# A change to a kernel

A Trainium2 kernel in raw Bass. Each change is traced through the code before it is run; then its result is given, and at the end why.

## The inputs

From the reference program:

~~~python
D_MODEL = 1024
BATCH = 1
SEQ = 512
DEPTH = 1
NSA_HEADS = 8
NSA_KV_GROUPS = 2
NSA_HEAD_DIM = 64
CMP_LEN = 32
CMP_STRIDE = 16
CMP_HIDDEN = 256
SEL_BLOCK = 64
SEL_TOPK = 16
WINDOW = 512
MLA_HEADS = 8
MLA_NOPE = 64
MLA_ROPE = 32
MLA_V = 64
MLA_Q_RANK = 384
MLA_KV_RANK = 256
ROPE_THETA = 10000.0
D_FF = 4 * D_MODEL
Q_BLOCK = 128
EPS = 1e-6
FORCE_BONUS = 1000.0
NSA_HG = NSA_HEADS // NSA_KV_GROUPS
NSA_Q_DIM = NSA_HEADS * NSA_HEAD_DIM
NSA_KV_DIM = NSA_KV_GROUPS * NSA_HEAD_DIM
IN_SPLITS = (NSA_Q_DIM, NSA_KV_DIM, NSA_KV_DIM, NSA_KV_DIM, NSA_KV_DIM, NSA_KV_DIM, NSA_KV_DIM,
             3 * NSA_HEADS, MLA_Q_RANK, MLA_KV_RANK, MLA_ROPE, D_MODEL, D_MODEL)
IN_DIM = sum(IN_SPLITS)
MIX_WIDTH = D_MODEL
M_HEADS = 4
M_HEAD_DIM = (MIX_WIDTH // 2) // M_HEADS
M_WIDTH = M_HEADS * M_HEAD_DIM
CONV_WIDTH = 4
CHUNK = 64
D_HEADS = 4
D_HEAD_DIM = (MIX_WIDTH // 2) // (2 * D_HEADS)
D_WIDTH = D_HEADS * 2 * D_HEAD_DIM
P_HEADS = 8
N_KEYS = 128
P_TOPK = 16
def setup_inputs(seed=0):
    out = dict(first_inputs(seed))
    for name, value in second_inputs(seed + 1).items():
        if name != "x":
            out[name + "_2"] = value
    return out
def setup_inputs(seed=0):
    import zlib
    import numpy as np
    out = dict(_drawn_inputs(seed))
    spreads = {}
    factors = {'b_ada': 3.286,
     'g_mix': 4.855,
     'pe_ck': 8.0,
     'w_ck1': 2.669,
     'pe_cv': 6.224,
     'g_cq': 8.0,
     'g_ckv': 8.0,
     'ada_b_2': 3.416,
     'norm1_g_2': 8.0,
     'conv_b_2': 25.184,
     'mlstm_norm_g_2': 8.0,
     'lambda_q1_2': 3.866,
     'lambda_k1_2': 3.61,
     'lambda_q2_2': 4.738,
     'lambda_k2_2': 4.072,
     'diff_norm_g_2': 8.0,
     'norm2_g_2': 8.0,
     'peer_w_query_2': 3.432,
     'peer_sub_keys_2': 3.425,
     'peer_u_2': 3.867,
     'peer_v_2': 3.453,
     'final_g_2': 8.416}
    for name, (base, spread) in spreads.items():
        noise = np.random.default_rng([zlib.crc32(name.encode()), seed]).standard_normal(out[name].shape)
        drawn = base * np.exp(spread * noise) if base else spread * noise
        out[name] = __import__('jax').numpy.asarray(drawn.astype(out[name].dtype))
    for name, factor in factors.items():
        out[name] = (out[name] * factor).astype(out[name].dtype)
    return out
~~~

## The kernel

This version passes the check below. Parts that the changes do not touch are left out, as marked.

~~~python
from contextlib import ExitStack
import numpy as np
import concourse.bass as bass
from concourse import mybir
ALU = mybir.AluOpType
ACT = mybir.ActivationFunctionType
AXX = mybir.AxisListType.X
F32 = mybir.dt.float32
U32 = mybir.dt.uint32
P = 128
D = 1024
S = 512
T = S // P
# ... lines 14 to 48 left out
for _n in range(NPICK):
    _s = slot_of(_n)
    PREVIOUS[_n] = _seen.get(_s)
    TURN[_n] = 0 if PREVIOUS[_n] is None else TURN[PREVIOUS[_n]] + 1
    _seen[_s] = _n
    PE_BEFORE[_n + 1] = PE_BEFORE[_n] + on_pe(_n)
    DVE_BEFORE[_n + 1] = DVE_BEFORE[_n] + (not on_pe(_n))
# ... lines 56 to 62 stand in the diff
]
BLOCK0, MM0, EV0, MM_THROUGH = {}, {}, {}, []
_b = _m = _e = 0
for _name, _blocks in STREAM:
    BLOCK0[_name], MM0[_name], EV0[_name] = _b, _m, _e
    for _mm, _ev in _blocks:
        _b, _m, _e = _b + 1, _m + _mm, _e + _ev
# ... lines 70 to 79 left out
CONSTS = [("ident", 128), ("mask", 512), ("rope", 512), ("sel", 512), ("iota", 16), ("quad", 4)]
# ... lines 81 to 92 left out
def build(nc, ap, out):
    with ExitStack() as ctx:
        def sb(name, shape, dt=F32):
            return ctx.enter_context(nc.sbuf_tensor(name, shape, dt))
        def sem(name):
            return ctx.enter_context(nc.semaphore(name))
# ... lines 99 to 112 left out
        arena = sb("arena", [P, ARENA])
        def area(kib, *dims, parts=P):
            n = int(np.prod(dims))
            o = int(kib * 256)
            assert o + n <= ARENA, (kib, dims)
            a = arena[0:parts, o:o + n]
            if len(dims) == 2:
                return a.rearrange("p (a b) -> p a b", a=dims[0])
            if len(dims) == 3:
                return a.rearrange("p (a b c) -> p a b c", a=dims[0], b=dims[1])
            return a
        def prow(name, a=0, b=None, rows=slice(0, P)):
            w = dict(PARAMS)[name]
            return prm[rows, PCOL[name] + a:PCOL[name] + (w if b is None else b)]
        def const(name, rows=slice(0, P)):
            return cst[rows, CCOL[name]:CCOL[name] + dict(CONSTS)[name]]
        ident = const("ident")
        mask = const("mask")
        zT = area(0, 14, S)
        vtok = area(28, T, 256)
        qm = area(72, 8, S)
        km = area(0, 8, S)
        vm = area(64, T, S)
        alibi = area(72, 8, S)
# ... lines 137 to 142 stand in the diff
        otmp = area(122, S)
        probN, probM = area(12, 4, S), area(16, 4, S)
        soft = area(108, 6, S)
        probT2 = area(75, 3, S)
        cqT = area(64, 3, S)
        ckvT = zT[:, 11:13, :]
        rt = area(118, 2, S)
# ... lines 150 to 157 left out
        gT = area(32, 16, S)
# ... lines 159 to 199 left out
        def small(a, n, rows=slice(0, P)):
# ... lines 201 to 213 left out
        ssf = small(84, 4)
        prm_loaded, x_loaded, cst_loaded = sem("params_loaded"), sem("x_loaded"), sem("consts_loaded")
        ready = sem("constants_ready")
        w_loaded = [sem("w_loaded0"), sem("w_loaded1")]
        mm_done = sem("mm_done")
        evac = sem("evac")
        tables = sem("tables_loaded")
# ... lines 221 to 227 stand in the diff
            sem(n) for n in ("nrm_sq", "nrm_mm", "nrm_ms", "nrm_rt", "nrm_inv", "nrm_spread", "nrm_h", "nrm_shifted"))
        stored = sem("stored")
        class Own:
            def __init__(self, eng, s):
                self.eng, self.s, self.n = eng, s, 0
            def __call__(self, ins):
                self.n += 1
                ins.then_inc(self.s, 1)
                self.eng.wait_ge(self.s, self.n)
            def mark(self, ins):
                self.n += 1
                ins.then_inc(self.s, 1)
            def wait(self):
# ... lines 241 to 249 stand in the diff
            return PS[rows, b, 0:n]
        def block_arrived(pe, n):
            pe.wait_ge(w_loaded[n % 2], 16 * (n // 2 + 1))
        def norm_act(act, name, src, n, dst=None, shift=None, ready=None, second=None):
            b, k = NORM0[name]
            i = 0
            for c in range(n):
                if ready is not None:
                    ready(c)
                for gain in (1.0,) if second is None else (1.0, second(c)):
                    if b + i >= 2:
                        act.wait_ge(nrm_mm, b + i - 1)
                    act.activation(sq[:, i % 2, :], src(c), ACT.Square, scale=gain).then_inc(nrm_sq, 1)
# ... lines 263 to 266 left out
            if shift is not None:
                for c in range(n):
                    act.wait_ge(nrm_h, b + c + 1)
                    act.activation(dst(c), dst(c), ACT.Identity, bias=shift(c)).then_inc(nrm_sh, 1)
# ... lines 271 to 283 left out
        def norm_after(pe, name, j):
# ... lines 285 to 287 left out
            elif j >= 2:
                norm_pe_chunk(pe, name, j - 2, KD)
        def norm_spread_pe(pe, name, b=2, part=0, nth=0):
            pe.wait_ge(nrm_inv, ROOTS_BEFORE[name] + nth + 1)
            for q in range(4):
                ins = pe.matmul(PS[:, b, tile(q)], const("quad")[:, q:q + 1].to_broadcast([P, P]), stat[:, tile(part)],
# ... lines 294 to 297 left out
        def norm_inverse(dve, name, n):
# ... lines 299 to 302 left out
            dve.tensor_scalar(stat[:, 0:P], bank(7, P), 1.0 / (n * P), EPS, ALU.mult, ALU.add).then_inc(nrm_ms, 1)
            dve.wait_ge(nrm_rt, k + 1)
            dve.reciprocal(stat[:, 0:P], stat[:, 0:P]).then_inc(nrm_inv, 1)
        def norm_apply(dve, name, src, n, dst, gain):
            dve.wait_ge(nrm_spread, ROOTS_BEFORE[name] + 1)
            for c in range(n):
                dve.scalar_tensor_tensor(out=dst(c), in0=src(c), scalar=gain(c), in1=bank(2),
                                         op0=ALU.mult, op1=ALU.mult).then_inc(nrm_h, 1)
        def norm_dve(dve, name, src, n, dst, gain):
            norm_inverse(dve, name, n)
            norm_apply(dve, name, src, n, dst, gain)
# ... lines 314 to 321 left out
        def ada_sum(dve, own, n, vec):
# ... lines 323 to 331 left out
            for k in range(1, KD):
                ins = dve.scalar_tensor_tensor(out=total, in0=w[:, k, :], scalar=vec(k), in1=total,
                                               op0=ALU.mult, op1=ALU.add)
# ... lines 335 to 343 left out
        def ada_bias(dve, own, dst, n0, n1, bias):
            dve.wait_ge(ada_taken, n1)
            o, w = ada_column(n0), 4 * (n1 - n0)
            c = slice(o % 48, o % 48 + w)
            own(dve.tensor_tensor(dst[:, c], PS[:, ada_bank(n0), o:o + w], bias[:, c], ALU.add))
        def chunk_pe(pe, name, j, lhs, rhs, dst=None, n=512, pre=None):
            if EV0[name] + j >= 2:
                pe.wait_ge(evac, EV0[name] + j - 1)
            o = bank(j % 2, n) if dst is None else dst
            for a, (l, r) in enumerate(zip(lhs, rhs)):
                if pre is not None:
                    pre(a)
                ins = pe.matmul(o, l, r, start=(a == 0), stop=(a == len(lhs) - 1))
            ins.then_inc(mm_done, 1)
# ... lines 358 to 368 left out
        def layer_pe_loop(pe, name, nblk, kc, act_in, n=512, pre=None):
            per = BLK // kc // P
            with pe.Fori(0, nblk // 2) as i:
                for s in range(2):
                    pe.wait_ge(w_loaded[s], i * 16 + 16 * (BLOCK0[name] // 2 + 1))
                    w = ring[s][:, :].rearrange("p (k m) -> p k m", k=kc)
                    for m in range(per):
                        j = s * per + m
                        pe.wait_ge(evac, i * (2 * per) + EV0[name] + j - 1)
# ... lines 378 to 382 left out
                        ins.then_inc(mm_done, 1)
        class Attention:
            def __init__(self, name, units, kind, probT):
# ... lines 386 to 388 left out
                self.weighed = sem(f"{name}_weighed")
# ... lines 390 to 399 left out
            def pe(self, pe):
                U = self.units
                for u in range(len(U) + 10):
                    if u < len(U):
                        if u >= 2:
                            pe.wait_ge(self.weighed, u - 1)
# ... lines 406 to 409 left out
                    if 0 <= v < len(U):
                        pe.wait_ge(self.weighed if self.kind == "mlstm" else self.exped, v + 1)
# ... lines 412 to 438 left out
            def act(self, act):
                U = self.units
                for u in range(len(U) + 10):
                    if u - 9 in self.last and self.out_act is not None:
                        t = U[u - 9]["tile"]
                        act.wait_ge(self.tok_turned, t + 1)
                        act.activation(self.out_act[:, :, tile(t)], bank(2 + u % 2).rearrange("p (c t) -> p c t", c=4),
                                       ACT.Copy).then_inc(self.tok_out, 1)
                    if u < len(U):
                        if self.kind == "mlstm":
                            if u >= 3:
                                act.wait_ge(self.weighed, u - 2)
                        else:
                            act.wait_ge(self.weighed, u + 1)
# ... lines 453 to 456 left out
                    if 0 <= v < len(U):
# ... lines 458 to 461 left out
                        act.activation(self.probT[0:r, v % 3, 0:n], PS[0:r, 2 + v % 2, 0:n], ACT.Copy).then_inc(self.copied, 1)
# ... lines 463 to 466 left out
            def dve(self, dve, own):
                U = self.units
                for u in range(len(U) + 10):
# ... lines 470 to 481 left out
                    if u < len(U):
# ... lines 483 to 489 left out
                        U[u]["weigh"](dve, own, u % 2, u % 3).then_inc(self.weighed, 1)
# ... lines 491 to 498 left out
        class Pairs:
            def __init__(self, name, pairs, probT, out):
# ... lines 501 to 503 left out
                self.weighed = sem(f"{name}_weighed")
# ... lines 505 to 510 left out
            def pe(self, pe):
                U = self.pairs
                for u in range(len(U) + 5):
                    if u < len(U):
                        if u >= 2:
                            pe.wait_ge(self.weighed, 2 * u - 2)
# ... lines 517 to 541 left out
            def act(self, act):
                U = self.pairs
                for u in range(len(U) + 5):
                    if u < len(U):
                        for i, unit in enumerate(U[u]["units"]):
                            act.wait_ge(self.weighed, 2 * u + i + 1)
                            unit["exp"](act, 2 * (u % 3) + i).then_inc(self.exped, 1)
                    v = u - 2
                    if 0 <= v < len(U):
                        for i, unit in enumerate(U[v]["units"]):
# ... lines 552 to 555 left out
                            act.activation(self.probT[0:r, 2 * (v % 2) + i, 0:n], PS[0:r, 4 + i, 0:n], ACT.Copy).then_inc(self.copied, 1)
# ... lines 557 to 562 left out
            def dve(self, dve, own):
                U = self.pairs
                for u in range(len(U) + 5):
                    self.fill_dve(dve, u)
                    if u < len(U):
# ... lines 568 to 570 left out
                        for i, unit in enumerate(U[u]["units"]):
                            unit["weigh"](dve, own, 2 * (u % 2) + i, 2 * (u % 3) + i).then_inc(self.weighed, 1)
# ... lines 573 to 651 left out
        class Differences:
            def __init__(self, units):
                self.units = units
                self.last = [u for u in range(len(units)) if u + 1 == len(units) or units[u + 1]["tile"] != units[u]["tile"]]
                self.scored, self.weighed, self.exped, self.mixed = (
                    sem(f"dif_{n}") for n in ("scored", "weighed", "exped", "mixed"))
# ... lines 658 to 661 left out
            def pe(self, pe):
                U = self.units
                for u in range(len(U) + 9):
                    if u < len(U):
                        if u >= 2:
                            pe.wait_ge(self.weighed, 2 * u - 2)
# ... lines 668 to 701 left out
            def act(self, act):
                U = self.units
                for u in range(len(U) + 9):
                    if u < len(U):
                        n = U[u]["keys"]
                        for p in range(2):
                            m = 2 * (u % 3) + p
                            act.wait_ge(self.weighed, 2 * u + p + 1)
# ... lines 710 to 712 left out
                    if 0 <= v < len(U):
# ... lines 714 to 717 left out
                        act.activation(probT2[:, v % 2, 0:n], bank(4, n), ACT.Copy).then_inc(self.copied, 1)
# ... lines 719 to 722 left out
            def dve(self, dve, own):
                U = self.units
                for u in range(len(U) + 9):
# ... lines 726 to 731 left out
                    if u - 4 in self.last:
                        t = U[u - 4]["tile"]
                        dve.wait_ge(self.summed, u - 3)
                        dve.tensor_copy(otok, bank(5)).then_inc(self.banks_free, 1)
                        dve.wait_ge(self.banks_free, t + 1)
                        head_ms(dve, own, self)
                    if u < len(U):
# ... lines 739 to 742 left out
                        for p in range(2):
                            m = 2 * (u % 3) + p
                            dve.tensor_tensor_reduce(soft[:, m, 0:n], PS[:, 2 * (u % 2) + p, 0:n], mask[:, (T - 1 - t) * P:S],
                                                     -NSA_SCALE, BIG, ALU.add, ALU.min, nmx6[:, m:m + 1]).then_inc(self.weighed, 1)
# ... lines 747 to 789 left out
        nsa = Pairs("nsa", nsa_pairs(), probN, onT)
# ... lines 791 to 793 left out
        def head_ms(dve, own, att):
            own(dve.tensor_tensor(otmp, otok, otok, ALU.mult))
            own(dve.tensor_reduce(ss4[:, 0:4], heads(otmp, MH), AXX, ALU.add))
            dve.tensor_scalar(ss4[:, 0:4], ss4[:, 0:4], 1.0 / P, EPS, ALU.mult, ALU.add).then_inc(att.ms_ready, 1)
        def mls_finish(dve, own, t):
# ... lines 799 to 803 left out
            ins = dve.tensor_tensor(heads(otok, MH), heads(bank(4), MH), per_head(coef[:, 0:4], MH, P), ALU.mult)
# ... lines 805 to 819 left out
        def gab_pe(pe, u):
# ... lines 821 to 824 left out
            if part == 0:
                if j % 4 == 0:
                    block_arrived(pe, g)
                if j > 0:
                    pe.wait_ge(evac, EV0["gab"] + j)
            w = ring[g % 2][:, :].rearrange("p (k m) -> p k m", k=KD)
            for k in range(4 * part, 4 * part + 4):
                ins = pe.matmul(bank(7), w[:, k, tile(j % 4)], hT[:, k, :], start=(k == 0), stop=(k == KD - 1))
            if part == 1:
                ins.then_inc(mm_done, 1)
        def gab_dve(dve, u):
            j = u // 2 - 1
            if 0 <= j < 16 and u % 2 == 0:
                dve.wait_ge(mm_done, MM0["gab"] + j + 1)
                dve.tensor_copy(gT[:, j, :], bank(7)).then_inc(evac, 1)
        def on_pe_part(pe, u):
# ... lines 841 to 843 left out
            if part == 0:
                if j == 0:
                    block_arrived(pe, BLOCK0["on"])
                else:
                    pe.wait_ge(evac, EV0["on"] + j)
            w = ring[BLOCK0["on"] % 2][:, :].rearrange("p (k m) -> p k m", k=4)
            for k in range(2 * part, 2 * part + 2):
                ins = pe.matmul(bank(7), w[:, k, tile(j)], onT[:, k, :], start=(k == 0), stop=(k == 3))
            if part == 1:
                ins.then_inc(mm_done, 1)
        def on_dve_part(dve, u):
            j = u // 2 - 1
            if 0 <= j < 8 and u % 2 == 0:
                dve.wait_ge(mm_done, MM0["on"] + j + 1)
                if j == 0:
                    dve.wait_ge(gt_sig, 16)
                dve.tensor_tensor(gT[:, j, :], gT[:, j, :], bank(7), ALU.mult).then_inc(evac, 1)
        def in2b_pe(pe, u):
# ... lines 862 to 865 left out
            if part == 0:
                if j % 4 == 0:
                    block_arrived(pe, g)
                if j >= 2:
                    pe.wait_ge(evac, EV0["in2b"] + j - 1)
            w = ring[g % 2][:, :].rearrange("p (k m) -> p k m", k=KD)
            for k in range(4 * part, 4 * part + 4):
                lhs, rhs = (w[:, k, tile(j % 4)], hT[:, k, :]) if j < 8 else (hT[:, k, tile(j - 8)], w[:, k, :])
                ins = pe.matmul(bank(5 + j % 2), lhs, rhs, start=(k == 0), stop=(k == KD - 1))
            if part == 1:
                ins.then_inc(mm_done, 1)
        def in2b_dve(dve, u):
            j = u // 2 - 1
            if 0 <= j < 12 and u % 2 == 0:
                dve.wait_ge(mm_done, MM0["in2b"] + j + 1)
                dve.tensor_copy(dqk[:, j, :] if j < 8 else dv[:, j - 8, :], bank(5 + j % 2)).then_inc(evac, 1)
        def out2_pe(pe, u):
# ... lines 883 to 886 left out
            if part == 0:
                if j % 4 == 0:
                    block_arrived(pe, g)
                if j > 0:
                    pe.wait_ge(evac, EV0["out2"] + j)
            w = ring[g % 2][:, :].rearrange("p (k m) -> p k m", k=KD)
            for k in range(2 * part, 2 * part + 2):
                ins = pe.matmul(bank(6), w[:, k, tile(j % 4)], catT[:, k, :], start=(k == 0), stop=(k == 3))
            if part == 1:
                ins.then_inc(mm_done, 1)
        def out2_dve(dve, u):
            j = u // 2 - 1
            if 0 <= j < 8 and u % 2 == 0:
                dve.wait_ge(mm_done, MM0["out2"] + j + 1)
                take_out2(dve, j, bank(6)).then_inc(evac, 1)
        def take_out2(dve, j, products):
            return dve.scalar_tensor_tensor(out=xT[:, j, :], in0=products, scalar=modc2[:, 16 + j:17 + j],
                                            in1=xT[:, j, :], op0=ALU.mult, op1=ALU.add)
        mla.fill_pe, mla.fill_dve = on_pe_part, on_dve_part
# ... lines 906 to 912 stand in the diff
        y_tmp = sem("y_tmp")
        fc_sq = sem("fc_squared")
        cv_sum = sem("conv_summed")
        gr, gr_x = sem("gate_rows"), sem("gate_rows_abs")
        sk_loaded, sk_done = sem("subkeys_loaded"), sem("subkey_scores")
        dot_ok, gate_ok, wexp_ok, diag_ok = sem("dots"), sem("gates"), sem("expert_weights"), sem("diagonals")
        v_dve, v_pe = sem("values_added_dve"), sem("values_added_pe")
# ... lines 920 to 934 left out
        def _(sp):
            sp.wait_ge(ada_first[3], 16)
            for n in range(NBLK):
                if n >= 2:
                    sp.wait_ge(mm_done, MM_THROUGH[n - 2])
# ... lines 940 to 945 left out
        def _(pe):
# ... lines 947 to 955 left out
            for n in range(4):
# ... lines 957 to 959 left out
                for m in range(4 if n < 3 else 2):
                    chunk_pe(pe, name, 4 * n + m, [w[:, k, tile(m)] for k in range(KD)], [hT[:, k, :] for k in range(KD)],
# ... lines 962 to 964 left out
            for t in range(T):
                chunk_pe(pe, name, 14 + t, [hT[:, k, tile(t)] for k in range(KD)],
# ... lines 967 to 978 left out
            fence(pe, "pe")
            for r in range(2):
# ... lines 981 to 987 left out
                ins.then_inc(mm_done, 1)
            for r in range(2):
                q = slice(64 * r, 64 * r + 62)
# ... lines 991 to 1000 left out
            pe.wait_ge(c_copy, 2)
            for g in range(NG):
                for hc in range(2):
                    ins = pe.matmul(PS[0:NC, 1, 128 + g * DH:128 + (g + 1) * DH],
                                    hidv[:, hc * 62 + g * NC:hc * 62 + (g + 1) * NC],
                                    prow("cv2", hc * DH, (hc + 1) * DH), start=(hc == 0), stop=(hc == 1))
# ... lines 1007 to 1024 stand in the diff
            w = ring[BLOCK0["om"] % 2][:, :].rearrange("p (k m) -> p k m", k=4)
            for m in range(8):
                chunk_pe(pe, "on", 8 + m, [w[:, k, tile(m)] for k in range(4)], [omT[:, k, :] for k in range(4)])
            layer_pe(pe, "out1", 2, KD, lambda k: yT[:, k, :], pre=lambda k: pe.wait_ge(y_tmp, k + 1),
                     after=lambda j: norm_after(pe, "mid", j))
            norm_after(pe, "mid", 8)
# ... lines 1031 to 1033 left out
            fence(pe, "pe")
# ... lines 1035 to 1048 left out
            for n in range(5):
# ... lines 1050 to 1052 left out
                for m in range(1 if n == 2 else 4):
                    j = 4 * n + m - (3 if n > 2 else 0)
                    if n == 3:
                        chunk_pe(pe, name, j, [hT[:, k, tile(m)] for k in range(KD)], [w[:, k, :] for k in range(KD)])
                    else:
                        chunk_pe(pe, name, j, [w[:, k, tile(m)] for k in range(KD)], [hT[:, k, :] for k in range(KD)],
                                 pre=(lambda k: normed(pe, "fin", k)) if j == 0 else None)
                    if j == 14:
                        pe.wait_ge(gr, 1)
                        for h in range(MH):
                            ins = pe.matmul(PS[:, 2 + h, :], const("sel", slice(0, 4))[:, tile(h)], grow[0:4, 4, :],
# ... lines 1064 to 1071 left out
            fence(pe, "pe")
            mls.pe(pe)
            fence(pe, "pe")
            dif.pe(pe)
            fence(pe, "pe")
            for j in range(8):
                w = ring[(BLOCK0["out2"] + j // 4) % 2][:, :].rearrange("p (k m) -> p k m", k=KD)
                chunk_pe(pe, "out2", 8 + j, [w[:, k, tile(j % 4)] for k in range(4, KD)], [catT[:, k, :] for k in range(4, KD)])
# ... lines 1080 to 1087 left out
            def turn(src, t, half, b):
                for c in range(4):
                    ins = pe.transpose(PS[:, b, tile(c)], src[:, 4 * half + c, tile(t)], ident)
                return ins
            for i, (half, c) in enumerate(QUERIES):
# ... lines 1093 to 1096 left out
                chunk_pe(pe, "pq", i, [w[:, k, tile(c % 4)] for k in range(KD)],
# ... lines 1098 to 1102 left out
                if h is not None:
                    pe.wait_ge(evac, EV0["pq"] + QUERIES.index((0, 2 * h + 1)) + 1)
# ... lines 1105 to 1110 left out
            for k in range(KD):
                ins = pe.matmul(PS[:, 6 + k // 4, tile(k % 4)], modc2[:, 40 + k:41 + k].to_broadcast([P, P]), ident,
# ... lines 1113 to 1119 left out
            def values(n0, n1):
                for n in range(n0, n1):
# ... lines 1122 to 1130 left out
                    for b in range(2):
                        ins = pe.matmul(bank(6 + b), diag[:, k % NDIAG, :], rows[slot_of(n)][:, D + b * 512:D + (b + 1) * 512],
# ... lines 1133 to 1135 left out
            pe.wait_ge(evac, EV0["pq"] + len(QUERIES))
# ... lines 1137 to 1155 left out
        def _(act):
# ... lines 1157 to 1166 left out
            for dst, src in ((alibi, ap["alibi"]), (biasc, ap["biasc"])):
                act.dma_start(dst, src).then_inc(tables, 16)
            n = "in1"
            for j in range(18):
                act.wait_ge(mm_done, MM0[n] + j + 1)
                if j < 14:
                    act.activation(zT[:, j, :], bank(j % 2), ACT.Copy).then_inc(evac, 1)
                else:
                    act.activation(vtok[:, j - 14, :], bank(j % 2, 256), ACT.Copy).then_inc(evac, 1)
                if j == 13:
                    norm_act(act, "cq", lambda c: zT[:, 8 + c, :], 3)
                if j == 14:
                    norm_act(act, "ckv", lambda c: zT[:, 11 + c, :], 2)
                if j == 15:
                    act.wait_ge(nrm_mm, NORM0["mid"][0])
                    act.activation(sq[0:24, 0, :], zT[0:24, 13, :], ACT.Sigmoid).then_inc(g_sig, 1)
                if j == 16:
                    act.wait_ge(g_turn, 1)
                    act.activation(gtok, PS[:, 6, 0:96], ACT.Copy)
            fence(act, "act")
            for r in range(2):
                q = slice(64 * r, 64 * r + 62)
                act.wait_ge(mm_done, MM0["ck"] + r + 1)
                act.activation(hsil[q, :], PS[q, 2 + r, 0:256], ACT.Silu).then_inc(c_hid, 1)
# ... lines 1191 to 1200 stand in the diff
            act.activation(small(494, 1), ones[:, 0:1], ACT.Sqrt)
            norm_act(act, "mid", lambda c: xT[:, c, :], KD, lambda c: hT[:, c, :], lambda c: modc[:, 24 + c:25 + c],
                     ready=lambda c: act.wait_ge(evac, EV0["out1"] + c + 1))
            with act.Fori(0, 4) as i:
                for j in range(8):
                    act.wait_ge(evac, i * 8 + (EV0["fc1"] + j + 1))
                    act.activation(aT[:, bass.ds(i * 8 + j, 1), :].rearrange("p a n -> p (a n)"), rbuf[:, j % 2, :],
                                   ACT.Square).then_inc(fc_sq, 1)
            fence(act, "act")
            norm_act(act, "fin", lambda c: xT[:, c, :], KD, lambda c: hT[:, c, :], lambda c: modc2[:, c:c + 1],
                     ready=lambda c: act.wait_ge(evac, EV0["fc2"] + c + 1), second=lambda c: prow("g_final", c, c + 1))
            n = "in2a"
            for j in range(17):
                act.wait_ge(mm_done, MM0[n] + j + 1)
                if j < 8:
                    ins = act.activation(uT[:, j, 3:S + 3], bank(j % 2), ACT.Copy)
                elif j == 8:
                    ins = act.activation(zG, bank(j % 2), ACT.Copy)
                elif j < 13:
                    ins = act.activation(mv[:, j - 9, :], bank(j % 2), ACT.Copy)
                else:
                    ins = act.activation(mo[:, j - 13, :], bank(j % 2), ACT.Sigmoid)
                ins.then_inc(evac, 1)
# ... lines 1224 to 1231 left out
                if j == 12:
                    act.wait_ge(gr, 1)
                    act.activation(grow[0:4, 6, :], grow[0:4, 5, :], ACT.Copy, scale=-1.0).then_inc(gr_act, 1)
# ... lines 1235 to 1237 left out
                if j == 15:
                    act.wait_ge(gr_pe, 1)
                    act.activation(abc, PS[:, 2:6, :], ACT.Copy).then_inc(gr_act, 1)
                    act.wait_ge(gr_pe, 2)
                    act.activation(tok8, PS[:, 6, 0:32], ACT.Copy)
            fence(act, "act")
            mls.act(act)
            fence(act, "act")
            dif.act(act)
            fence(act, "act")
            act.dma_start(skw, ap["subkeys"]).then_inc(sk_loaded, 16)
            norm_act(act, "n2", lambda c: xT[:, c, :], KD, lambda c: hT[:, c, :], lambda c: modc2[:, 24 + c:25 + c],
                     ready=lambda c: act.wait_ge(evac, EV0["out2"] + 8 + c + 1))
            def copy_h2(b):
                act.wait_ge(tt_pe, b + 1)
                act.activation(h2tok[0][:, b * 512:(b + 1) * 512], bank(6 + b), ACT.Copy).then_inc(tt_ev, 1)
            def gate_exps(head):
                t, s16 = head // PH, slice(PK * (head % PH), PK * (head % PH) + PK)
# ... lines 1256 to 1258 left out
            def copy_scores(t):
                act.wait_ge(sk_done, PH + t)
                act.wait_ge(pk_top, t)
                act.activation(sc.rearrange("p (a b c) n -> p b a (c n)", a=2, b=4),
                               PS[:, 2:6, :].rearrange("p b (a n) -> p b a n", a=2), ACT.Copy).then_inc(pk_ev, 1)
            def weights(n0, n1):
                for n in range(n0, n1):
# ... lines 1266 to 1270 left out
                    act.activation(wexp[:, t, e:e + 1], dots[:, e:e + 1], ACT.Copy, scale=gate[:, t, e:e + 1]).then_inc(wexp_ok, 1)
                    if on_pe(n):
# ... lines 1273 to 1276 left out
                        act.activation(diag[:, k % NDIAG, :], ident, ACT.Copy, scale=wexp[:, t, e:e + 1]).then_inc(diag_ok, 1)
# ... lines 1278 to 1284 left out
                    if t < T - 1 and e == 40:
# ... lines 1286 to 1289 left out
                        act.activation(h2tok[(t + 1) % 2].rearrange("p (a n) -> p a n", a=2), PS[:, 0:2, :],
                                       ACT.Copy).then_inc(tt_ev, 1)
            for i, (half, c) in enumerate(QUERIES):
                act.wait_ge(mm_done, MM0["pq"] + i + 1)
                act.activation(pqt[:, c, 256 * half:256 * half + 256], bank(i % 2, 256), ACT.Copy).then_inc(evac, 1)
                h = SCORES_AFTER.get(i)
                if h is not None:
                    act.wait_ge(sk_done, h + 1)
                    act.activation(sc[:, 2 * h:2 * h + 2, :].rearrange("p a n -> p (a n)"),
                                   PS[:, 2 + h % 4, (h // 4) * 256:(h // 4 + 1) * 256], ACT.Copy).then_inc(pk_ev, 1)
# ... lines 1300 to 1309 left out
            act.activation(g2row[:, :, :], PS[:, 6:8, :], ACT.Copy).then_inc(g2_ev, 1)
# ... lines 1311 to 1314 left out
        def _(dve):
# ... lines 1316 to 1321 left out
            own(dve.scalar_tensor_tensor(out=scl[:, 0:8], in0=modc[:, 8:16], scalar=1.0, in1=prow("g_mix"),
                                         op0=ALU.add, op1=ALU.mult))
# ... lines 1324 to 1330 left out
            dve.wait_ge(evac, EV0["in1"] + 8)
            for r in range(2):
                src = zT[:, 6 + r, :]
                for g in range(NG):
                    dve.tensor_copy(stk[r][0:64, g, :], src[g * DH:(g + 1) * DH, :]).then_inc(c_stk, 1)
                    dve.tensor_copy(stk[r][64:128, g, 0:S - 1], src[g * DH:(g + 1) * DH, 1:S]).then_inc(c_stk, 1)
                dve.wait_ge(c_stk, 4 * r + 4)
                for a in range(2):
                    tok = stk[r].rearrange("p g (j s) -> p g j s", s=16)[:, :, a:a + NC, 0:16:2]
                    pos = prow("pek" if r == 0 else "pev", 8 * a, 8 * a + 8)
                    for g in range(NG):
# ... lines 1342 to 1350 stand in the diff
            dve.wait_ge(c_mm, 1)
            own(dve.tensor_copy(kcT, PS[:, 0, 128:128 + NC]))
            dve.wait_ge(c_mm, 2)
            own(dve.tensor_copy(vcm[0:NC, :], PS[0:NC, 1, 128:256]))
            fence(dve, "dve")
# ... lines 1356 to 1379 stand in the diff
            fence(dve, "dve")
            for j in range(8, 16):
                dve.wait_ge(mm_done, MM0["on"] + j + 1)
                if j >= 10:
                    dve.wait_ge(y_tmp, j - 9)
                dve.tensor_tensor(ytmp[:, j % 2, :], gT[:, j, :], bank(j % 2), ALU.mult).then_inc(evac, 1)
                dve.wait_ge(evac, EV0["on"] + j + 1)
                dve.tensor_tensor(yT[:, j - 8, :], gT[:, j - 8, :], ytmp[:, j % 2, :], ALU.add).then_inc(y_tmp, 1)
            def residual(name, mod, gcol, before=None, done=0):
                for j in range(8):
                    if before is not None:
                        before(j)
                    dve.wait_ge(mm_done, MM0[name] + done + j + 1)
                    dve.scalar_tensor_tensor(out=xT[:, j, :], in0=bank(j % 2), scalar=mod[:, gcol + j:gcol + j + 1],
                                             in1=xT[:, j, :], op0=ALU.mult, op1=ALU.add).then_inc(evac, 1)
            residual("out1", modc, 16)
            own(dve.scalar_tensor_tensor(out=scl[:, 0:8], in0=modc[:, 32:40], scalar=1.0, in1=prow("g_mlp"),
                                         op0=ALU.add, op1=ALU.mult))
# ... lines 1398 to 1401 left out
            with dve.Fori(0, 4) as i:
                for j in range(8):
                    dve.wait_ge(mm_done, i * 8 + (MM0["fc1"] + j + 1))
                    dve.wait_ge(fc_sq, i * 8 + (j + 1))
                    dve.tensor_scalar(rbuf[:, j % 2, :], bank(j % 2), 0.0, None, ALU.max).then_inc(evac, 1)
            fence(dve, "dve")
# ... lines 1408 to 1413 left out
            own(dve.scalar_tensor_tensor(out=scl[:, 0:8], in0=modc2[:, 8:16], scalar=1.0, in1=prow("n1g"),
                                         op0=ALU.add, op1=ALU.mult))
# ... lines 1416 to 1419 left out
            own.mark(dve.tensor_scalar(stat[:, P:2 * P], bank(7, P), EPS / D, EPS * EPS, ALU.mult, ALU.add))
            own(dve.tensor_scalar(stat[:, 0:P], bank(7, P), 1.0 / D, EPS, ALU.mult, ALU.add))
            dve.scalar_tensor_tensor(out=stat[:, P:2 * P], in0=PS[:, 7, P:2 * P], scalar=1.0 / D, in1=stat[:, P:2 * P],
                                     op0=ALU.mult, op1=ALU.add).then_inc(nrm_ms, 1)
# ... lines 1424 to 1427 left out
            for c in range(KD):
                dve.scalar_tensor_tensor(out=hT[:, c, :], in0=xT[:, c, :], scalar=scl[:, c:c + 1], in1=bank(2),
# ... lines 1430 to 1432 left out
            for c in range(KD):
                dve.scalar_tensor_tensor(out=xT[:, c, :], in0=xT[:, c, :], scalar=prow("g_final", c, c + 1), in1=bank(3),
# ... lines 1435 to 1437 left out
            for c in range(8):
                dve.wait_ge(evac, EV0["in2a"] + c + 1)
                for j in range(4):
                    wj = prow("convw", 4 * c + j, 4 * c + j + 1)
                    src = uT[:, c, j:j + S]
                    if j == 0:
                        own(dve.tensor_scalar(qk2[:, c, :], src, wj, None, ALU.mult))
                    else:
                        ins = dve.scalar_tensor_tensor(out=qk2[:, c, :], in0=src, scalar=wj, in1=qk2[:, c, :],
                                                       op0=ALU.mult, op1=ALU.add)
# ... lines 1448 to 1450 left out
            dve.wait_ge(evac, EV0["in2a"] + 9)
            f = slice(32, 36)
            own(dve.tensor_scalar(grow[f, 0, :], zG[f, :], prow("gb_f", rows=f), None, ALU.add))
# ... lines 1454 to 1457 left out
            r4 = slice(0, 4)
            own(dve.tensor_tensor(grow[r4, 0, :], grow[f, 2, :], grow[f, 1, :], ALU.subtract))
            own(dve.memset(grow[r4, 1, :], 1.0))
            own(dve.tensor_tensor_scan(grow[r4, 2, :], grow[r4, 1, :], grow[r4, 0, :], 0.0, ALU.mult, ALU.add))
            own(dve.scalar_tensor_tensor(out=grow[r4, 4, :], in0=zG[r4, :], scalar=prow("gb_i", rows=r4), in1=grow[r4, 2, :],
                                         op0=ALU.add, op1=ALU.subtract))
            own(dve.memset(grow[r4, 1, :], 0.0))
            own(dve.tensor_tensor_scan(grow[r4, 5, :], grow[r4, 4, :], grow[r4, 1, :], 0.0, ALU.max, ALU.add))
            dve.tensor_tensor(grow[r4, 3, :], grow[r4, 2, :], grow[r4, 5, :], ALU.add).then_inc(gr, 1)
            for a in range(2):
                own(dve.tensor_tensor_reduce(otmp[:, 0:64], prow("lam", 128 * a, 128 * a + 64), prow("lam", 128 * a + 64, 128 * a + 128),
                                             1.0, 0.0, ALU.mult, ALU.add, lamc[:, a:a + 1]))
# ... lines 1470 to 1472 left out
            own(dve.tensor_scalar(lamc[:, 4:5], lamc[:, 6:7], 0.2, None, ALU.add))
            dve.wait_ge(gr_act, 4)
            for h in range(MH):
                own(dve.tensor_tensor(abcm[:, h, :].rearrange("p (t s) -> p t s", t=T), abc[:, h, :].rearrange("p (t s) -> p t s", t=T),
                                      mask[:, 3 * P:].unsqueeze(1).to_broadcast([P, T, P]), ALU.add))
            fence(dve, "dve")
            mls.dve(dve, own)
            fence(dve, "dve")
            dif.dve(dve, own)
            fence(dve, "dve")
            residual("out2", modc2, 16, done=8)
            own(dve.scalar_tensor_tensor(out=scl[:, 0:8], in0=modc2[:, 32:40], scalar=1.0, in1=prow("n2g"),
                                         op0=ALU.add, op1=ALU.mult))
            norm_dve(dve, "n2", lambda c: xT[:, c, :], KD, lambda c: hT[:, c, :], lambda c: scl[:, c:c + 1])
            def top16(src, val, idx):
                own(dve.max(val[:, 0:8], src))
                own(dve.max_index(idx[:, 0:8], val[:, 0:8], src))
# ... lines 1490 to 1512 left out
            def pick_pairs(t, h):
                own(dve.tensor_tensor(cand.rearrange("p (a b) -> p a b", a=PK),
                                      tkv[:, 2 * h, :].unsqueeze(2).to_broadcast([P, PK, PK]),
                                      tkv[:, 2 * h + 1, :].unsqueeze(1).to_broadcast([P, PK, PK]), ALU.add))
                s16 = slice(PK * h, PK * h + PK)
                top16(cand, fval[:, s16], fpos[:, s16])
                dve.tensor_tensor(gate[:, t, s16], fval[:, s16], fval[:, PK * h:PK * h + 1].to_broadcast([P, PK]), ALU.subtract)\
                   .then_inc(pk_mx, 1)
            def pick_experts(t, h):
                s16 = slice(PK * h, PK * h + PK)
# ... lines 1523 to 1526 left out
                own(dve.tensor_tensor(oneh, fpf.unsqueeze(3).to_broadcast([P, 2, PK, PK]),
                                      const("iota").unsqueeze(1).unsqueeze(1).to_broadcast([P, 2, PK, PK]), ALU.is_equal))
                own(dve.tensor_tensor(oneh, oneh, tkf.unsqueeze(2).to_broadcast([P, 2, PK, PK]), ALU.mult))
                own(dve.tensor_reduce(selv, oneh, AXX, ALU.add))
                own(dve.scalar_tensor_tensor(out=exf, in0=selv[:, 0, :], scalar=float(NKEY), in1=selv[:, 1, :],
                                             op0=ALU.mult, op1=ALU.add))
                dve.tensor_copy(eidx[:, t, s16], exf).then_inc(experts_ok, 1)
                dve.wait_ge(experts_ok, PH * t + h + 1)
            def pick_gates(t, h):
                s16 = slice(PK * h, PK * h + PK)
# ... lines 1537 to 1541 left out
            def dot(n):
# ... lines 1543 to 1547 left out
                dve.tensor_tensor_reduce(u, u, h2tok[t % 2], 1.0, 0.0, ALU.mult, ALU.add, dots[:, e:e + 1]).then_inc(dot_ok, 1)
            def value(n):
# ... lines 1550 to 1556 left out
                else:
                    dve.wait_ge(v_dve, k)
                    dve.scalar_tensor_tensor(out=a, in0=v, scalar=wexp[:, t, e:e + 1], in1=a, op0=ALU.mult, op1=ALU.add)\
                       .then_inc(v_dve, 1)
            def last(t, step):
                a = acc[t % 2]
                h0 = a.rearrange("p (a n) -> p a n", a=2)
                if step == 0:
                    dve.wait_ge(v_dve, DVE_BEFORE[(t + 1) * NSLOT])
                    dve.wait_ge(v_pe, PE_BEFORE[(t + 1) * NSLOT])
                    dve.tensor_tensor(h0, h0, PS[:, 6:8, :], ALU.add).then_inc(v_taken, 1)
# ... lines 1568 to 1570 left out
                if step == 2:
                    dve.wait_ge(x_turned, t + 1)
                    dve.tensor_tensor(h0, h0, PS[:, 0:2, :], ALU.add).then_inc(x_taken, 1)
                if step == 3:
                    dve.wait_ge(x_taken, t + 1)
                    own(dve.tensor_tensor_reduce(fsq, a, a, 1.0, 0.0, ALU.mult, ALU.add, ssf[:, 1:2]))
                    dve.tensor_scalar(ssf[:, 0:1], ssf[:, 1:2], 1.0 / D, EPS, ALU.mult, ALU.add).then_inc(fin_ms, 1)
# ... lines 1578 to 1602 left out
                    value(n)
            for step in range(5):
                last(T - 1, step)
        @block.gpsimd
        def _(pool):
            for n in range(4):
                pool.dma_start(ada_buffer(n), ap["ada"][n]).then_inc(ada_first[n], 16)
# ... lines 1610 to 1616 stand in the diff
                t, e, j = n // NSLOT, n % NSLOT, slot_of(n)
                if n % PK == 0:
                    pool.wait_ge(experts_ok, n // PK + 1)
                if n == EARLY + 4:
                    pool.wait_ge(mm_done, MM0["pq"] + len(QUERIES))
                m = PREVIOUS[n]
                if m is not None and on_pe(m):
                    pool.wait_ge(v_pe, PE_BEFORE[m] + 1)
                elif m is not None:
                    pool.wait_ge(v_dve, DVE_BEFORE[m] + 1)
                pool.indirect_dma_start(rows[j], None, ap["peer_uv"],
                                        bass.IndirectOffsetOnAxis(ap=eidx[:, t, e:e + 1], axis=0)).then_inc(landed[j], 16)
def lay_out(inp):
# ... lines 1630 to 1649 left out
    uq = w["w_uq"]
    uqh = []
    for h in range(8):
        m = uq[:, h * 96:(h + 1) * 96]
# ... lines 1654 to 1690 left out
def shape_tables():
# ... lines 1692 to 1702 left out
    rope = np.zeros((P, S))
    rope[64:80], rope[80:96] = np.cos(ang), np.cos(ang)
    rope[96:112], rope[112:128] = -np.sin(ang), np.sin(ang)
# ... lines 1706 to 1710 left out
    tab = dict(quad=quad, ident=np.eye(P), mask=mask, rope=rope, sel=sel, iota=np.broadcast_to(np.arange(PK), (P, PK)))
# ... lines 1712 to 1723 left out
~~~

## The check

Each version is built for the chip and then run in the instruction-level simulator with its race detector on. The run must end, and the outputs must be finite and agree with the reference within bounds. A version can fail by a data race, a semaphore race, a deadlock, NaN or inf, wrong values, a read of memory that it has not written, or a refusal by the build. The simulator fills memory that was never written with NaN and refuses most reads of bytes that still belong to an earlier tile.

## Change 1, to the kernel above

~~~diff
--- before.py
+++ after.py
@@ -56,7 +56,7 @@
 MIX_FENCE = 6
 STREAM = [
     ("in1", [(4, 4)] * 3 + [(6, 6)]), ("ck", [(1, 0)]), ("cv", [(1, 0)]), ("gab", [(4, 4)] * 4),
-    ("uq", [(8, 8)]), ("ukv", [(8, 8)]), ("on", [(8, 8)]), ("om", [(8, 8)]), ("out1", [(4, 4)] * 2),
+    ("uq", [(8, 8)]), ("ukv", [(8, 6)]), ("on", [(8, 8)]), ("om", [(8, 8)]), ("out1", [(4, 4)] * 2),
     ("fc1", [(4, 4)] * 8), ("fc2", [(1, 1)] * 8),
     ("in2a", [(4, 4)] * 2 + [(1, 1)] + [(4, 4)] * 2), ("in2b", [(4, 4)] * 3), ("out2", [(12, 12), (4, 4)]),
     ("pq", [(10, 10), (6, 6), (8, 8), (8, 8)]),
@@ -137,6 +137,7 @@
         biasc = area(88, T, 8, NC)
         onT = area(92, 4, S)
         omT = area(100, 4, S)
+        krot = area(122, S)
         sneg = area(108, 3, S)
         prob = area(114, 3, S)
         otok = area(120, S)
@@ -221,7 +222,7 @@
         ada_loaded = [sem("ada_loaded0"), sem("ada_loaded1")]
         ada_first = [sem(f"ada_first{n}") for n in range(4)]
         ada_summed, ada_taken = sem("ada_summed"), sem("ada_taken")
-        stage_done = sem("stage_done")
+        stage_done = {e: sem(f"stage_done_{e}") for e in ("pe", "act", "dve")}
         act_own = sem("act_own")
         dve_own = sem("dve_own")
         nrm_sq, nrm_mm, nrm_ms, nrm_rt, nrm_inv, nrm_spread, nrm_h, nrm_sh = (
@@ -241,9 +242,14 @@
                 self.eng.wait_ge(self.s, self.n)
         fences = {}
         def fence(eng, name):
+            k = passes(eng, name)
+            for e in ("pe", "act", "dve"):
+                if e != name:
+                    eng.wait_ge(stage_done[e], k)
+        def passes(eng, name):
             k = fences[name] = fences.get(name, 0) + 1
-            eng.drain().then_inc(stage_done, 1)
-            eng.wait_ge(stage_done, 3 * k)
+            eng.drain().then_inc(stage_done[name], 1)
+            return k
         def tile(i):
             return slice(i * P, (i + 1) * P)
         def bank(b, n=512, rows=slice(0, P)):
@@ -906,7 +912,7 @@
         dif.fill_pe, dif.fill_dve = out2_pe, out2_dve
         nsa.fill_pe, nsa.fill_dve = gab_pe, gab_dve
         mls.fill_pe, mls.fill_dve = in2b_pe, in2b_dve
-        gt_sig = sem("mix_gates_sigmoid")
+        gt_sig, lifted = sem("mix_gates_sigmoid"), sem("mla_lifted")
         g_sig, g_turn = sem("gates_sigmoid"), sem("gates_turned")
         c_stk, c_win, c_hid, c_turn, c_copy, c_mm = (
             sem(n) for n in ("cmp_stacked", "cmp_windows", "cmp_silu", "cmp_turned", "cmp_copied", "cmp_out"))
@@ -1007,18 +1013,25 @@
             ins.then_inc(c_mm, 1)
             fence(pe, "pe")
             nsa.pe(pe)
-            fence(pe, "pe")
+            passes(pe, "pe")
+            pe.wait_ge(nsa.weighed, 2 * len(nsa.pairs))
             block_arrived(pe, BLOCK0["uq"])
             w = ring[BLOCK0["uq"] % 2][:, 0:3 * D].rearrange("p (k m) -> p k m", k=3)
             for h in range(NH):
+                if h >= 2:
+                    pe.wait_ge(lifted, h - 1)
                 chunk_pe(pe, "uq", h, [w[:, k, tile(h)] for k in range(3)], [cqT[:, k, :] for k in range(3)])
             block_arrived(pe, BLOCK0["ukv"])
             w = ring[BLOCK0["ukv"] % 2][:, 0:2 * D].rearrange("p (k m) -> p k m", k=2)
             for c in range(4):
+                pe.wait_ge(lifted, 7 + c)
                 chunk_pe(pe, "uq", 8 + c, [w[:, k, tile(c)] for k in range(2)], [ckvT[:, k, :] for k in range(2)])
             for t in range(T):
-                chunk_pe(pe, "uq", 12 + t, [ckvT[:, k, tile(t)] for k in range(2)], [w[:, k, 512:1024] for k in range(2)])
-            fence(pe, "pe")
+                chunk_pe(pe, "uq", 12 + t, [ckvT[:, k, tile(t)] for k in range(2)], [w[:, k, 512:1024] for k in range(2)],
+                         dst=bank(4 + t % 2))
+            passes(pe, "pe")
+            pe.wait_ge(lifted, 12)
+            pe.wait_ge(evac, EV0["uq"] + 12)
             mla.pe(pe)
             fence(pe, "pe")
             block_arrived(pe, BLOCK0["om"])
@@ -1191,10 +1204,17 @@
             fence(act, "act")
             nsa.act(act)
             fence(act, "act")
-            with act.Fori(0, 2) as i:
-                for j in range(8):
-                    g = gT[:, bass.ds(i * 8 + j, 1), :].rearrange("p a n -> p (a n)")
-                    act.activation(g, g, ACT.Sigmoid).then_inc(gt_sig, 1)
+            for j in range(16):
+                act.wait_ge(mm_done, MM0["uq"] + j + 1)
+                if j < 8:
+                    act.activation(qm[0:64, j, :], bank(j % 2)[0:64, :], ACT.Copy).then_inc(lifted, 1)
+                    act.activation(km[64:96, j, :], krot[64:96, :], ACT.Copy)
+                    g = gT[:, 2 * j:2 * j + 2, :]
+                    act.activation(g, g, ACT.Sigmoid).then_inc(gt_sig, 2)
+                elif j < 12:
+                    act.activation(km[0:64, 2 * (j - 8), :], bank(j % 2)[0:64, :], ACT.Copy).then_inc(lifted, 1)
+                elif j >= 14:
+                    act.activation(vm[:, j - 12, :], bank(4 + j % 2), ACT.Copy).then_inc(lifted, 1)
             fence(act, "act")
             mla.act(act)
             fence(act, "act")
@@ -1342,9 +1362,15 @@
                         ins = dve.tensor_tensor(win[r][:, 8 * a:8 * a + 8, g, :], tok[:, g, :, :].rearrange("p j b -> p b j"),
                                                 pos.unsqueeze(2).to_broadcast([P, 8, NC]), ALU.add)
                     ins.then_inc(c_win, 1)
+            rope_k, rope_s = slice(64, 96), slice(96, 128)
+            def rotate(src, dst):
+                own(dve.tensor_tensor(rt[rope_k, 0, :], src[rope_k, :], const("rope", rope_k), ALU.mult))
+                own(dve.tensor_tensor(rt[rope_k, 1, :], src[rope_s, :], const("rope", rope_s), ALU.mult))
+                return dve.tensor_tensor(dst, rt[rope_k, 0, :], rt[rope_k, 1, :], ALU.add)
             norm_dve(dve, "cq", lambda c: zT[:, 8 + c, :], 3, lambda c: cqT[:, c, :], lambda c: prow("g_cq", c, c + 1))
             norm_dve(dve, "ckv", lambda c: zT[:, 11 + c, :], 2, lambda c: ckvT[:, c, :], lambda c: prow("g_ckv", c, c + 1))
             fence(dve, "dve")
+            own(rotate(zT[:, 13, :], krot[rope_k, :]))
             for r in range(2):
                 dve.wait_ge(c_turn, r + 1)
                 dve.tensor_copy(hid if r == 0 else hidv, PS[:, 4 + r, 0:124]).then_inc(c_copy, 1)
@@ -1356,24 +1382,15 @@
             dve.wait_ge(tables, 32)
             nsa.dve(dve, own)
             fence(dve, "dve")
-            rope_k, rope_s = slice(64, 96), slice(96, 128)
-            def rotate(src, dst):
-                own(dve.tensor_tensor(rt[rope_k, 0, :], src[rope_k, :], const("rope", rope_k), ALU.mult))
-                own(dve.tensor_tensor(rt[rope_k, 1, :], src[rope_s, :], const("rope", rope_s), ALU.mult))
-                return dve.tensor_tensor(dst, rt[rope_k, 0, :], rt[rope_k, 1, :], ALU.add)
-            own(rotate(zT[:, 13, :], km[rope_k, 0, :]))
-            own(dve.tensor_copy(km[rope_k, 1:8, :], km[rope_k, 0:1, :].to_broadcast([32, 7, S])))
-            for j in range(16):
+            for j in range(14):
                 dve.wait_ge(mm_done, MM0["uq"] + j + 1)
-                b = bank(j % 2)
                 if j < 8:
-                    own(dve.tensor_copy(qm[0:64, j, :], b[0:64, :]))
-                    ins = rotate(b, qm[rope_k, j, :])
+                    dve.wait_ge(evac, EV0["uq"] + j)
+                    ins = rotate(bank(j % 2), qm[rope_k, j, :])
                 elif j < 12:
-                    own(dve.tensor_copy(km[0:64, 2 * (j - 8), :], b[0:64, :]))
-                    ins = dve.tensor_copy(km[0:64, 2 * (j - 8) + 1, :], b[64:128, :])
+                    ins = dve.tensor_copy(km[0:64, 2 * (j - 8) + 1, :], bank(j % 2)[64:128, :])
                 else:
-                    ins = dve.tensor_copy(vm[:, j - 12, :], b)
+                    ins = dve.tensor_copy(vm[:, j - 12, :], bank(4 + j % 2))
                 ins.then_inc(evac, 1)
             fence(dve, "dve")
             mla.dve(dve, own)
@@ -1610,7 +1627,8 @@
             pool.wait_ge(w_loaded[0], 16)
             for n in range(4, 24):
                 if n == 12:
-                    pool.wait_ge(stage_done, 3 * MIX_FENCE)
+                    for e in ("pe", "act", "dve"):
+                        pool.wait_ge(stage_done[e], MIX_FENCE)
                 pool.wait_ge(ada_summed, n - 3 if n < 6 else n - 1)
                 pool.dma_start(ada_buffer(n), ap["ada"][n]).then_inc(ada_loaded[n % 2], 16)
             for n in range(NPICK):
~~~

### Trace

1. The hunks in order.
- STREAM: `ukv` goes from (8, 8) to (8, 6), so `EV0` from "on" onward drops by 2 and `MM0` stays.
- `krot = area(122, S)` is new, 122 to 124 KiB, the same bytes as `otmp`.
- `stage_done` becomes three semaphores. `fence` is split into `passes` (drain, increment) and the waits. `lifted` is new.
- PE: the fences after nsa and after uq/ukv become `passes` plus waits on `nsa.weighed`, `lifted` and `evac`. The V chunks go to banks 4 and 5.
- ACT: 16 trips copy into `qm`, `km` and `vm`, and `gT` sigmoids go two chunks at a time with `then_inc(gt_sig, 2)`.
- DVE: `rotate` moves up and krot is computed before nsa. The uq loop has 14 trips.
- Pool waits on three semaphores at `MIX_FENCE`.

2. Evac total. DVE runs `range(14)` with one `evac` increment each: 8 + 6 = 14, equal to 8 in "uq" plus 6 in "ukv". ACT increments `evac` nowhere in this stage. `chunk_pe(..., 15)` waits for `EV0["uq"]+14`, the final value, reached by DVE trip 13, which needs only mm_done of chunk 13. No cycle. `on` trip 1 waits for EV0["on"]+1 = EV0["uq"]+15, supplied by `on_dve_part` trip 0. This closes.

3. Banks 0 and 1. Each chunk j < 12 now has two readers. ACT takes rows 0:64 and increments `lifted` to j+1. DVE takes rows 64:128 and increments `evac`. PE chunk 2 waits for lifted 1 and evac EV0+1, so both readers of chunk 0 are done. Chunk 7 waits for lifted 6 and evac +6 (chunk 5 read). Chunk 8 (c=0) waits for lifted 7; chunk 11 waits for 10 and evac +10 (chunk 9 read). Every reuse is covered on both sides.

4. Do ACT and DVE collide in one bank? ACT reads partitions 0 to 63, quadrants 0 and 1. DVE reads 64:96 and 96:128, quadrants 2 and 3. The Trainium skill's PSUM page says collisions are per bank and 32-partition quadrant, and that different quadrants of one bank ran clean. Closed by `bank(j % 2)[0:64, :]` against `rope_k`, `rope_s` and `[64:128, :]`.

5. V chunks. t=0 goes to bank 4, t=1 to 5, t=2 to 4, t=3 to 5. Chunk 14 waits for evac +13 (DVE trip 12 read bank 4); chunk 15 waits for +14 (trip 13 read bank 5). ACT reads j=14 from bank 4 and j=15 from bank 5. All match. Earlier nsa reads of banks 4 and 5 by ACT end before ACT's fence, and the `lifted` values PE waits for come after it.

6. First uq chunk without a fence. PE waits for `nsa.weighed` at 2*len(pairs), so every score bank has been read by its weigh. The chunk writes bank 0 or 1. The printed Pairs code has ACT reading banks 4+i, not 0 or 1; the gab fill uses bank 7. PE lines 517 to 541 are left out, so any output turn there cannot be placed. `cqT` (64 to 70 KiB) was finished before the earlier fence. Nothing writes vm (also 64 to 72) until mm_done of chunk 12.

7. mla.pe without a fence. It waits for lifted 12 and evac +12. ACT writes `qm[0:64, j]`, increments, then writes `km[64:96, j]` with no increment. Is the last such copy, j=7, complete when PE reads km? It precedes the j=8 copy that increments `lifted` to 9, in ACT's queue. The PSUM page calls the ScalarE queue strict FIFO and says updates fire at completion. PE waits for 12, so three further copies lie behind it. qm rope rows come with evac +8 and odd km chunks with +12.

8. Does mla.pe touch something still live? The V reads of banks 4 and 5 and the vm writes can be running. Which class mla is lies in left-out lines. `probM` has four slots, the shape Pairs uses. There, the first score trips use banks 0 to 3, and PE waits for weighed before trip 2. Transposes into 4+i wait for exps, which ACT makes only after its fence 4, and that fence waits for DVE's drain. Thus the vm copies of both engines precede any bank 4 or 5 write and any vm read. Under Attention the scores likewise precede weighed. The on fill reads onT, finished before ACT's fence 3, which `lifted` implies. Bank 7's last gab reader is counted below EV0["uq"]. These close.

9. Arena overlaps at the new accesses. km (0 to 16) overlaps probN (12 to 20): ACT and DVE write it only after fence 3, which waits for PE's drained nsa pass. qm (72 to 88) overlaps alibi: same fence. ckvT (22 to 26) overlaps probM (16 to 24): mla.act writes probM after fence 4, which waits for PE's pass after all ckvT reads. rt (118 to 122) overlaps soft (108 to 120): DVE uses it after fence 3, before its own fence 4.

10. krot lifetime. DVE writes it after its first fence, from `zT[:, 13, :]`, complete by then. ACT reads it after fence 3. Does nsa write 122 to 124? The printed users of `otmp` are `head_ms` (dif, and otok-related work for mls) and the lambda rows, all later. Soft, prob and otok end at 122. The early rt use could meet stk, win or hid; their placements and the nsa helpers are left out and nothing printed overlaps.

11. rotate's temporaries. Trip j first writes rt after `wait_ge(evac, EV0["uq"] + j)`, so the preceding trip's final add has read it. Within a trip `own` orders the two products before the add. Each multiply has zT or PSUM and the table on matching partitions. krot's products read quadrant 2 then quadrant 3 for both inputs. Legal.

12. Fence counts. DVE: in1, compress, nsa, uq, mla are 1 to 5, and after fc1 is 6. ACT has the same. PE's two `passes` count as 3 and 4, then mla is 5 and the next is 6. Waiting on each at 6 means what 18 meant. No fence waits on its own engine's value, but its drain precedes its waits. DVE fence 3 needs PE pass 3, issued before the uq chunks, so no cycle: PE chunk 2 waits for lifted 1, ACT needs DVE pass 3, all reachable.

13. `gt_sig`: eight sigmoids over chunks 2j and 2j+1 cover 0 to 15 and add 16; `on_dve_part` waits for 16. Is an increment of 2 legal on a compute instruction? The Trainium skill's overview gives compute semaphores an increment of 1. It does not describe a refusal, and `then_inc` takes a value. This remains a build risk that the printed lines do not settle. The ACT operands of the copies into qm and km start at partition 0 or 64 with 64 or 32 rows.

14. Weighing. No fault follows from printed lines. The residual risks are the increment of 2 and unseen users of 118 to 124 KiB. The riskiest new access is PE starting mla while the vm copies run; it is closed by `pe.wait_ge(lifted, 12)`, `pe.wait_ge(evac, EV0["uq"] + 12)` and the exps lying behind ACT's fence. The forecast is a pass.

Verdict before the run: it passes the check (chance of passing: 77 in 100).

### Result

The version passed the check. It also gave the right result on a Trainium2 chip.

## Why change 1 passed

A near version failed with a data race:

~~~text
RaceCondition: Single-core race (core 0)
WRITE(arena) without proper synchronization with prior op READ(arena) which is DVE instruction #490, but this WRITE is only synchronized with DVE instructions through #489.
Prior Instruction I-9492 : DVE TensorTensor wait:S[dve_own]>=215 out=[dt.float32@arena_set+2072832:[[32100, 32], [1, 512]]] in=[dt.float32@arena_set+2084608:[[32100, 32], [1, 512]], dt.float32@arena_set+2085120:[[32100, 32], [1, 512]]] op=AluOpType.add  update:S[evac]++1
[cut]
~~~

From that version to this one:

~~~diff
--- before.py
+++ after.py
@@ -223,5 +223,5 @@
         ada_first = [sem(f"ada_first{n}") for n in range(4)]
         ada_summed, ada_taken = sem("ada_summed"), sem("ada_taken")
-        stage_done = sem("stage_done")
+        stage_done = {e: sem(f"stage_done_{e}") for e in ("pe", "act", "dve")}
         act_own = sem("act_own")
         dve_own = sem("dve_own")
@@ -243,7 +243,12 @@
         fences = {}
         def fence(eng, name):
+            k = passes(eng, name)
+            for e in ("pe", "act", "dve"):
+                if e != name:
+                    eng.wait_ge(stage_done[e], k)
+        def passes(eng, name):
             k = fences[name] = fences.get(name, 0) + 1
-            eng.drain().then_inc(stage_done, 1)
-            eng.wait_ge(stage_done, 3 * k)
+            eng.drain().then_inc(stage_done[name], 1)
+            return k
         def tile(i):
             return slice(i * P, (i + 1) * P)
@@ -1009,5 +1014,5 @@
             fence(pe, "pe")
             nsa.pe(pe)
-            pe.drain().then_inc(stage_done, 1)
+            passes(pe, "pe")
             pe.wait_ge(nsa.weighed, 2 * len(nsa.pairs))
             block_arrived(pe, BLOCK0["uq"])
@@ -1025,5 +1030,5 @@
                 chunk_pe(pe, "uq", 12 + t, [ckvT[:, k, tile(t)] for k in range(2)], [w[:, k, 512:1024] for k in range(2)],
                          dst=bank(4 + t % 2))
-            pe.drain().then_inc(stage_done, 1)
+            passes(pe, "pe")
             pe.wait_ge(lifted, 12)
             pe.wait_ge(evac, EV0["uq"] + 12)
@@ -1381,4 +1386,5 @@
                 dve.wait_ge(mm_done, MM0["uq"] + j + 1)
                 if j < 8:
+                    dve.wait_ge(evac, EV0["uq"] + j)
                     ins = rotate(bank(j % 2), qm[rope_k, j, :])
                 elif j < 12:
@@ -1622,5 +1628,6 @@
             for n in range(4, 24):
                 if n == 12:
-                    pool.wait_ge(stage_done, 3 * MIX_FENCE)
+                    for e in ("pe", "act", "dve"):
+                        pool.wait_ge(stage_done[e], MIX_FENCE)
                 pool.wait_ge(ada_summed, n - 3 if n < 6 else n - 1)
                 pool.dma_start(ada_buffer(n), ap["ada"][n]).then_inc(ada_loaded[n % 2], 16)
~~~

It holds most narrowly in the shared scratch `rt`. Each `rotate` of the uq loop ends with a DVE add that reads `rt[rope_k, 0, :]` and `rt[rope_k, 1, :]` and increments only `evac`. The next trip's first multiply overwrites `rt[rope_k, 0, :]`. Before the change, `own(dve.tensor_copy(qm[0:64, j, :], b[0:64, :]))` stood between them. Its wait on `dve_own` came after a later DVE instruction and so covered the add. The change moves that copy to ACT, and `dve.wait_ge(evac, EV0["uq"] + j)` takes over: at j = 1 it needs the increment of trip 0's add.

The near version lacks that line. Its message names a DVE add that reads two adjacent blocks and does `S[evac]++1`, with a later WRITE(arena) synchronized only through #489, not #490. Offsets 2084608 and 2072832 differ by 11776 floats, 46 KiB, which is `rt` at 118 minus `qm` at 72. So the add is trip 0's. The writer is cut; it is likely trip 1's first multiply. The deciding rule: a write needs a wait or an explicit drain that covers the earlier DVE read. With the DVE multiply as the writer, issue order on one engine is not enough. The two versions also differ in the `stage_done` split, which this message does not concern.

The trace in hindsight. The forecast was right. Step 11 decided it, naming `wait_ge(evac, EV0["uq"] + j)` as the guard of `rt`. Step 14 ranked the early start of `mla.pe` as the riskiest access, while the near version's run points to the `rt` reuse that step 11 closed. The pass settles step 13's doubt: `then_inc(gt_sig, 2)` builds and works. It also settles, for the simulator and the reported chip run, the doubts that rested on left-out lines: the rest of the nsa code in steps 6 and 10, the class of `mla` in step 8, and the placement of stk, win and hid in step 10.

To carry over. When a same-engine instruction with its own completion wait is moved to another engine, check which scratch reuse that wait also ordered, and that a new wait covers the last reader before the next trip's write.
